# A change to a kernel

A Trainium2 kernel in raw Bass. Each change is traced through the code before it is run; then its result is given, and at the end why.

## The inputs

From the reference program:

~~~python
D_MODEL = 1024
BATCH = 1
SEQ = 512
DEPTH = 2
HEAD_DIM = 64
FOX_HEADS = 6
DIFF_HEADS = 4
DIFF_QK_DIM = 32
DIFF_V_DIM = 64
DSA_HEADS = 6
DSA_KV_DIM = 64
IDX_HEADS = 4
IDX_DIM = 64
DSA_TOPK = 256
ROPE_THETA = 500000.0
ROPE_FRACTION = 4
Q_BLOCK = 128
NORM_EPS = 1e-6
FFN_HIDDEN = -(-8 * D_MODEL // (3 * 256)) * 256
MIX_WIDTH = FOX_HEADS * HEAD_DIM + DIFF_HEADS * DIFF_V_DIM + DSA_HEADS * HEAD_DIM
SPLIT_SIZES = (
    FOX_HEADS * HEAD_DIM,
    FOX_HEADS * HEAD_DIM,
    FOX_HEADS * HEAD_DIM,
    FOX_HEADS,
    DIFF_HEADS * 2 * DIFF_QK_DIM,
    DIFF_HEADS * 2 * DIFF_QK_DIM,
    DIFF_HEADS * DIFF_V_DIM,
    DSA_HEADS * HEAD_DIM,
    DSA_KV_DIM,
    DSA_KV_DIM,
    IDX_HEADS * IDX_DIM,
    IDX_DIM,
    IDX_HEADS,
)
IN_WIDTH = sum(SPLIT_SIZES)
GRID_W = 64
CTX_LEN = 256
ROPE_THETA_2 = 10000.0
A_HEADS = 8
A_KV_HEADS = 2
A_WINDOW = 128
A_BLOCK = 128
B_HEADS = 8
B_Q_LORA = 384
B_KV_LORA = 256
B_NOPE = 64
B_ROPE = 32
B_V = 64
B_BLOCK = 128
def setup_inputs(seed=0):
    out = dict(first_inputs(seed))
    for name, value in second_inputs(seed + 1).items():
        if name != "x":
            out[name + "_2"] = value
    return out
def setup_inputs(seed=0):
    import zlib
    import numpy as np
    out = dict(_drawn_inputs(seed))
    spreads = {}
    factors = {'attn_norm': 4.018,
     'fox_qn': 8.0,
     'fox_kn': 8.0,
     'diff_qn': 8.0,
     'diff_kn': 8.0,
     'diff_lk1': 4.837,
     'diff_lq2': 2.741,
     'diff_subln': 8.0,
     'dsa_qn': 8.0,
     'dsa_kn': 8.0,
     'ffn_norm': 4.813,
     'ctx_2': 3.185,
     'ada_b_2': 8.0,
     'norm_g_2': 8.0,
     'a_sink_2': 8.0,
     'b_q_norm_g_2': 8.0,
     'b_w_uq_2': 5.306,
     'b_kv_norm_g_2': 8.0,
     'c_rpb_2': 8.0}
    for name, (base, spread) in spreads.items():
        noise = np.random.default_rng([zlib.crc32(name.encode()), seed]).standard_normal(out[name].shape)
        drawn = base * np.exp(spread * noise) if base else spread * noise
        out[name] = __import__('jax').numpy.asarray(drawn.astype(out[name].dtype))
    for name, factor in factors.items():
        out[name] = (out[name] * factor).astype(out[name].dtype)
    return out
~~~

## The kernel

This version passes the check below. Parts that the changes do not touch are left out, as marked.

~~~python
from contextlib import ExitStack
import numpy as np
import concourse.bass as bass
from concourse import mybir
F32 = mybir.dt.float32
F32R = mybir.dt.float32r
ALU = mybir.AluOpType
ACT = mybir.ActivationFunctionType
AX = mybir.AxisListType
ds = bass.ds
P = 128
DM = 1024
KD = DM // P
S = 512
CTX = 256
DEPTH = 2
EPS = 1e-6
# ... lines 18 to 20 left out
NT = S // P
# ... lines 22 to 43 left out
ROW_AT = {}
# ... lines 45 to 53 left out
CONST_AT = {}
# ... lines 55 to 58 left out
CONST_W = _n
# ... lines 60 to 62 left out
        lo, hi = CONST_AT[name]
# ... lines 64 to 97 left out
    def add(self, counts, times=1):
        for k, v in counts.items():
            self[k] = self[k] + v * times
    def at(self, counts, i):
        b = Base(self)
        for k, v in counts.items():
            b[k] = self[k] + i * v
        return b
class Chain:
    def __init__(self, sem):
        self.sem, self.n = sem, 1
    def step(self, ins):
        self.n = self.n + 1
        return ins.then_inc(self.sem, 1)
    def wait(self, e):
        if self.n != 1:
            e.wait_ge(self.sem, self.n)
def build_program(nc, I, consts, out):
    ctx = ExitStack()
    with ctx:
        BASE, END = 16512, 229344
        off = [BASE]
        def at(name, shape, dt, offset):
            size = int(np.prod(shape[1:])) * 4
            assert offset + size <= END, (name, offset + size)
            return nc.alloc_sbuf_tensor_at(name, shape, dt, offset=offset)
# ... lines 124 to 130 left out
        cols = fixed("cols", [P, 127])
        rows_l = fixed("rows_l", [P, ROW_W])
        cond = fixed("cond", [P, KD, 2])
        mod = fixed("mod", [P, DEPTH, 24, 2])
        ones = fixed("ones", [P, P])
        stat = fixed("stat", [P, 32])
        lam = fixed("lam", [P, 8])
        eps_col = fixed("eps_col", [P, 1])
# ... lines 139 to 145 left out
        w_raw = [at(f"w_raw{i}", [P, 2048], F32, W0 + 8192 * i) for i in range(2)]
        w_high = [at(f"w_high{i}", [P, 2048], F32R, W0 + 16384 + 8192 * i) for i in range(2)]
        w_low = [at(f"w_low{i}", [P, 2048], F32R, W0 + 32768 + 8192 * i) for i in range(2)]
        X0 = W0 + 49152
        x_t = at("x_t", [P, KD, S], F32, X0)
        R = X0 + KD * S * 4
        xc_t = at("xc_t", [P, KD, CTX], F32, R)
        R2 = R + KD * CTX * 4
# ... lines 154 to 198 left out
        x_rows = at("x_rows", [P, NT, DM], F32, R + 49152)
# ... lines 200 to 208 left out
        B1 = R2 + 49152
# ... lines 210 to 225 left out
        k_c = at("k_c", [P, NA, DM], F32, B1 + 16384)
        v_c = at("v_c", [P, NA, DM], F32, B1 + 40960)
        zc_out = at("zc_out", [P, 2, S], F32, B1 + 65536)
# ... lines 229 to 238 stand in the diff
        q_high = at("q_high", [P, 2, NA, P], F32R, W0 + 24576)
        k_high = at("k_high", [P, 2, NA, P], F32R, W0 + 40960)
# ... lines 241 to 254 left out
        pad_rows = at("pad_rows", [CH, 16, 128], F32, PJ_END + 24576)
        ps = ctx.enter_context(nc.psum_tensor("ps", [P, 8, 512], F32))
# ... lines 257 to 262 stand in the diff
            sems[name] = ctx.enter_context(nc.semaphore(name))
            return sems[name]
        class Signals:
            pass
        sig = Signals()
        sig.x_loaded = semaphore("x_loaded")
        sig.x_half0 = semaphore("x_half0")
        sig.x_half1 = semaphore("x_half1")
        sig.consts = semaphore("consts")
        sig.pad_done = semaphore("pad_done")
        sig.pad_store = semaphore("pad_store")
        sig.out_stored = semaphore("out_stored")
        sig.out_scaled = semaphore("out_scaled")
        sig.w_high_done = semaphore("w_high_done")
        sig.w_low_done = semaphore("w_low_done")
        sig.w_used = semaphore("w_used")
        sig.bank_done = semaphore("bank_done")
        sig.evac_act = semaphore("evac_act")
        sig.evac_vec = semaphore("evac_vec")
        sig.sq_ready = semaphore("sq_ready")
        sig.sq_added = semaphore("sq_added")
        sig.ctx_copied = semaphore("ctx_copied")
        sig.gate_scaled = semaphore("gate_scaled")
        sig.silu_scaled = semaphore("silu_scaled")
        sig.sum_step = semaphore("sum_step")
        sig.root_ready = semaphore("root_ready")
        sig.inv_ready = semaphore("inv_ready")
        sig.full_ready = semaphore("full_ready")
        sig.part_high = semaphore("part_high")
        sig.part_low = semaphore("part_low")
        sig.ctx_part = semaphore("ctx_part")
        sig.staged_ready = semaphore("staged_ready")
        sig.qk_bank = semaphore("qk_bank")
        sig.qk_ready = semaphore("qk_ready")
        sig.scores_ready = semaphore("scores_ready")
        sig.max_ready = semaphore("max_ready")
        sig.probs_ready = semaphore("probs_ready")
        sig.probs_turned = semaphore("probs_turned")
        sig.turned_ready = semaphore("turned_ready")
        sig.turned_second = semaphore("turned_second")
        sig.sum_inverse = semaphore("sum_inverse")
        sig.o_ready = semaphore("o_ready")
        sig.o_done = semaphore("o_done")
        sig.eps_ready = semaphore("eps_ready")
        sig.parts_squared = semaphore("parts_squared")
        sig.parts_summed = semaphore("parts_summed")
        sig.parts_rooted = semaphore("parts_rooted")
        sig.parts_ready = semaphore("parts_ready")
        sig.gate_signed = semaphore("gate_signed")
        sig.gate_logs = semaphore("gate_logs")
        sig.gate_ready = semaphore("gate_ready")
        sig.gates_summed = semaphore("gates_summed")
        sig.gate_copied = semaphore("gate_copied")
        sig.gate_low = semaphore("gate_low")
        sig.idx_rotated = semaphore("idx_rotated")
        sig.z_store0 = semaphore("z_store0")
        sig.z_store1 = semaphore("z_store1")
        sig.z_load0 = semaphore("z_load0")
        sig.silu_ready = semaphore("silu_ready")
        sig.prod_ready = semaphore("prod_ready")
        sig.bias_load0 = semaphore("bias_load0")
        sig.bias_load1 = semaphore("bias_load1")
        sig.bias_masked = semaphore("bias_masked")
        sig.pool_prep = semaphore("pool_prep")
        sig.mod_ready = semaphore("mod_ready")
        sig.side_landed = semaphore("side_landed")
        sig.ada_landed0 = semaphore("ada_landed0")
        sig.ada_landed1 = semaphore("ada_landed1")
        sig.ada_half = semaphore("ada_half")
        sig.ada_added = semaphore("ada_added")
        sig.ada_done = semaphore("ada_done")
# ... lines 334 to 339 stand in the diff
        sig.idx_copied = semaphore("idx_copied")
        sig.idx_scores = semaphore("idx_scores")
        sig.idx_relu = semaphore("idx_relu")
        sig.idx_used = semaphore("idx_used")
        sig.combined = semaphore("combined")
        sig.inverse_wide = semaphore("inverse_wide")
        sig.qk_high = semaphore("qk_high")
        sig.wide_ready = semaphore("wide_ready")
        sig.o_scaled = semaphore("o_scaled")
        sig.fold_ready = semaphore("fold_ready")
        sig.fold_taken = semaphore("fold_taken")
        sig.pair_squared = semaphore("pair_squared")
        sig.pair_summed = semaphore("pair_summed")
        sig.pair_rooted = semaphore("pair_rooted")
        sig.pair_inverse = semaphore("pair_inverse")
        sig.pair_wide = semaphore("pair_wide")
        sig.pair_done = semaphore("pair_done")
        sig.keep_ready = semaphore("keep_ready")
        sig.half_scored = semaphore("half_scored")
        sig.sink_ready = semaphore("sink_ready")
        sig.sink_exp = semaphore("sink_exp")
        sig.rope_staged = semaphore("rope_staged")
        sig.keys_staged = semaphore("keys_staged")
        sig.pair_staged = semaphore("pair_staged")
        names = list(sems)
        landed = [ctx.enter_context(nc.semaphore(f"w_landed{i}")) for i in range(2)]
        vec_chain, act_chain, pool_chain, pe_chain, sp_chain = (
            ctx.enter_context(nc.semaphore(n)) for n in ("vec_steps", "act_steps", "pool_steps", "pe_steps", "sp_steps"))
# ... lines 368 to 370 left out
        def cst(name):
            lo, hi = CONST_AT[name]
            return con[:, lo:hi]
        ident = cst("ident")
        def load_piece(e, B, j, src, nk, ncols):
            e.wait_ge(sig.w_low_done, B["piece"] + j + 1)
            dst = w_raw[j % 2][:, 0:nk * ncols].rearrange("p (k c) -> p k c", k=nk)
            e.dma_start(dst, src).then_inc(landed[j % 2], 16)
        def cut_high(e, B, j, size):
            e.wait_ge(landed[j % 2], B["pair"] * 16 + 16 * (j // 2 + 1))
            e.wait_ge(sig.w_used, B["piece"] + j + 1)
            e.activation(w_high[j % 2][:, 0:size], w_raw[j % 2][:, 0:size], ACT.Copy).then_inc(sig.w_high_done, 1)
        def cut_low(e, B, j, size):
# ... lines 384 to 389 stand in the diff
        def claim(e, bank):
            if bank in bank_free:
                name, value = bank_free[bank]
                e.wait_ge(sems[name], value)
        def release(bank, B, taken):
            name, k = taken
            bank_free[bank] = (name, B[name] + k)
        def three(e, dst, wh, wl, hh, hl, stationary, start, stop):
            for a, (w, h) in enumerate(((wh, hh), (wh, hl), (wl, hh))):
                lhs, rhs = (w, h) if stationary == "w" else (h, w)
                mm = e.matmul(dst, lhs, rhs, start=start and a == 0, stop=stop and a == 2)
            return mm
        def keep_warm(e, bank, n):
            for _ in range(n):
                e.matmul(ps[:, bank, 0:3 * P], ident_r[:], band_r[:], start=True, stop=True)
        class Stage:
            counts = {}
            paced = 0
            chase = False
            aside = False
            joined = False
            late = ()
            def sync(self, e, B, L, ch):
                pass
            scalar = vector = gpsimd = tensor = sync
        class Product(Stage):
            ring = 8
            def __init__(self, mode, src, groups, kts, width, hi, lo, evac, tokens=S, k_at=0, paced=0, joined=False):
# ... lines 418 to 421 left out
                self.spill = mode == "feat" and tokens > S
                self.all_banks = self.tiles * (2 if self.spill else 1)
# ... lines 424 to 429 stand in the diff
                self.counts = {k: v * groups for k, v in self.per.items()}
                if self.pieces % 2 == 0:
# ... lines 432 to 436 left out
            def bank(self, i, n):
                return (self.first_bank + i * self.all_banks + n) % self.ring
# ... lines 439 to 461 left out
            def sync(self, e, B, L, ch):
                for b, i, odd in self.each(B):
                    at_k = 0
                    for j, nk in enumerate(self.kts):
                        load_piece(e, b, j + odd, self.src(L, i, at_k, nk), nk, self.width)
                        at_k += nk
            def cuts(self, e, B, i, odd, cut):
                for j in range(1, self.pieces):
                    if not (i == 0 and j <= self.early):
# ... lines 471 to 476 stand in the diff
                    self.cuts(e, b, i, odd, cut_high)
                    self.evac.scalar(e, b, L, self, i, ch)
            def vector(self, e, B, L, ch):
                for b, i, odd in self.each(B):
                    self.cuts(e, b, i, odd, cut_low)
                    self.evac.vector(e, b, L, self, i, ch)
            def beside(self, e, B, L, i, j, n):
                pass
            def tensor(self, e, B, L, ch):
# ... lines 486 to 488 left out
                for b, i, odd in self.each(B):
                    k0, width = self.k_at, self.columns(i)
                    for j, nk in enumerate(self.kts):
                        need_piece(e, b, j + odd)
                        wh = w_high[(j + odd) % 2][:, 0:nk * width].rearrange("p (k c) -> p k c", k=nk)
# ... lines 494 to 564 left out
            def __init__(self, c, heads, width, at_, gains, turn):
                self.c, self.heads, self.width, self.at, self.gains, self.turn = c, heads, width, at_, gains, turn
# ... lines 567 to 605 left out
            def sync(self, e, B, L, ch):
                for b, i, odd in self.each(B):
                    for j in range(2):
                        if not (self.norm.opens and i == 0):
                            self.load(e, b, L, i, j)
# ... lines 611 to 774 left out
            def turn(self, e, ch, x, heads, width):
                half = width // 8
                cs, sn = (bc(cst(f"{f}{width}").rearrange("p (t d) -> p t d", t=NT).unsqueeze(2), [P, NT, heads, half]) for f in ("cos", "sin"))
                tmps = [rope_tmp[:, n, 0:NT * heads * half].rearrange("p (t h d) -> p t h d", t=NT, h=heads) for n in range(4)]
                return rotate(e, ch, x[:, :, :, 0:half], x[:, :, :, half:2 * half], cs, sn, tmps)
# ... lines 780 to 872 left out
            def __init__(self, dst, scale=1.0, view=lambda a: a):
                self.dst, self.scale, self.view = dst, scale, view
# ... lines 875 to 894 left out
            def vector(self, e, B, L, st, i, ch):
                self.share(e, B, L, st, i, 1)
        class RowsOut(CopyOut):
            def __init__(self, dst):
                super().__init__(lambda i, m, t0: dst(i, m))
# ... lines 900 to 917 left out
            def __init__(self, gate=None, follow=None):
                self.gate, self.follow = gate, follow
# ... lines 920 to 942 left out
            def __init__(self, k0, buf):
                self.k0, self.buf = k0, buf
# ... lines 945 to 962 left out
            def __init__(self, k0):
                self.k0 = k0
                g = VEC_AT["b_q_norm_g_2"]
                self.gain = lambda c: cols[:, g + c:g + c + 1]
# ... lines 967 to 970 left out
                return {"sq_ready": st.tiles, "sq_added": n, "part_high": st.all_banks, "part_low": st.all_banks}
            def taken(self, st, r):
                return "part_low", r + 1
            def squared(self, c):
                return lat_squares[:, c % 2, :] if self.added(c) else lat_sum[:, self.GROUP[c], :]
# ... lines 976 to 1009 left out
            def __init__(self, group, dst, view=lambda a: a):
                super().__init__(dst, view=view)
                self.group = group
# ... lines 1013 to 1019 left out
            def __init__(self, *args, **kw):
                super().__init__(*args, **kw)
                self.counts.update({"sum_step": 1, "root_ready": 1, "inv_ready": 1})
# ... lines 1023 to 1053 left out
            def __init__(self, *args, **kw):
                super().__init__(*args, **kw)
                self.counts["side_landed"] = 16 * self.pieces
# ... lines 1057 to 1134 left out
        class GatedOut(Evac):
# ... lines 1136 to 1144 left out
            def scalar(self, e, B, L, st, i, ch):
# ... lines 1146 to 1148 left out
                for m in range(2):
                    e.wait_ge(sig.prod_ready, B["prod_ready"] + m + 1)
                    e.activation(act_hi[:, i * 2 + m, :], gated[:, m, :], ACT.Copy).then_inc(sig.part_high, 1)
            def gpsimd(self, e, B, L, st, i, ch):
                for m in range(2):
                    e.wait_ge(sig.silu_ready, B["silu_ready"] + m + 1)
                    e.tensor_tensor(gated[:, m, :], gated[:, m, :], inv_wide[:], ALU.mult).then_inc(sig.silu_scaled, 1)
            def gates(self, e, B, st, i):
                for m in range(2):
                    self.need(e, B, st, m)
                    e.wait_ge(sig.part_low, B["part_low"])
                    e.tensor_tensor(gated[:, m, :], ps[:, st.bank(i, m), :], inv_wide[:], ALU.mult).then_inc(sig.gate_scaled, 1)
            def products(self, e, B, st, i):
                for m in range(2):
                    e.wait_ge(sig.silu_scaled, B["silu_scaled"] + m + 1)
                    self.need(e, B, st, 2 + m)
                    e.tensor_tensor(gated[:, m, :], ps[:, st.bank(i, 2 + m), :], gated[:, m, :], ALU.mult).then_inc(sig.prod_ready, 1)
                for m in range(2):
                    e.wait_ge(sig.part_high, B["part_high"] + m + 1)
# ... lines 1168 to 1176 stand in the diff
                self.paced = paced
                self.pieces, self.next_size, self.groups, self.first_bank = len(kts), 2048, 1, 0
# ... lines 1179 to 1184 left out
            def sync(self, e, B, L, ch):
                k = 0
                for j, nk in enumerate(self.kts):
                    load_piece(e, B, j, self.src(L, k, nk), nk, DM)
                    k = k + nk
# ... lines 1190 to 1203 left out
            def vector(self, e, B, L, ch):
                self.all_cuts(e, B, cut_low)
                self.evac.vector(e, B, L, self, 0, ch)
# ... lines 1207 to 1231 left out
            def __init__(self, L, name, squares_, size, opens=False):
                self.opens = opens
                self.gain = lambda k: cols[:, VEC_AT[name] + L * KD + k:VEC_AT[name] + L * KD + k + 1]
                self.squares_, self.size = squares_, size
                self.counts = {"part_high": KD, "part_low": KD, "sq_ready": KD, "sq_added": KD - 1}
            def scalar(self, e, B, L, ch):
                def square(k):
                    if k >= 3:
                        e.wait_ge(sig.sq_added, B["sq_added"] + k - 2)
                    dst = square_sum[:] if k == 0 else self.squares_[:, k % 2, :]
                    e.activation(dst, x_t[:, k, :], ACT.Square).then_inc(sig.sq_ready, 1)
# ... lines 1243 to 1252 left out
            def cut_chunk(self, e, B, k):
                e.wait_ge(sig.part_high, B["part_high"] + k + 1)
                e.scalar_tensor_tensor(out=h1_lo[:, k, :], in0=x_t[:, k, :], scalar=self.gain(k), in1=h1_hi[:, k, :].bitcast(F32),
                                       op0=ALU.mult, op1=ALU.subtract).then_inc(sig.part_low, 1)
            def cut_piece(self, e, B):
                cut_low(e, B, 1, self.size)
# ... lines 1259 to 1293 left out
            def __init__(self, src, hi, lo, reverse=False):
                turn = (lambda a: backwards(a)) if reverse else (lambda a: a)
                self.src = lambda k: turn(src[:, k, :])
                self.hi, self.lo = ((lambda k, a=a: a[:, k, :].rearrange("p (r c) -> p r c", c=64) if reverse else a[:, k, :]) for a in (hi, lo))
                self.counts = {"part_high": KD, "part_low": KD}
# ... lines 1299 to 1301 left out
            def vector(self, e, B, L, ch):
                for k in range(KD):
                    e.wait_ge(sig.part_high, B["part_high"] + k + 1)
                    e.tensor_tensor(self.lo(k), self.src(k), self.hi(k).bitcast(F32), ALU.subtract).then_inc(sig.part_low, 1)
        class WideUnit:
            def __init__(self, kind, group, head, chunk, t0, tiles, q, k, value, q_low=None, k_low=None):
                self.q_low, self.k_low = q_low, k_low
                self.kind, self.group, self.head, self.chunk, self.t0, self.tiles = kind, group, head, chunk, t0, tiles
                self.q, self.k, self.value = q, k, value
                self.cols = len(tiles) * P
        class WidePairs(Stage):
            ORDER = (("H0", 0), ("T1", 0), ("T1", 1), ("H0", 1), ("T1", 2), ("H1", 0), ("H0", 2), ("H1", 1), ("T0", 0), ("H1", 2), ("T0", 1), ("T0", 2))
            def __init__(self, units, turns, first_turn, prologue, o_all, vector_banks, grid=False, lows=()):
# ... lines 1315 to 1323 left out
                N, U = len(self.steps), len(units)
# ... lines 1325 to 1371 left out
            def tensor(self, e, B, L, ch):
# ... lines 1373 to 1456 left out
                for s in range(-1, self.N + 1):
# ... lines 1458 to 1465 left out
                    if s in self.mid:
                        self.spare_bank(e, B, ("turn", self.mid[s]))
                        turn(self.mid[s], 7)
                    if 1 <= s:
# ... lines 1470 to 1476 stand in the diff
                    e.wait_ge(sig.qk_bank, B["qk_bank"] + i + 1)
                    if i >= self.prologue and g >= 2:
                        last = max(s for s in range(self.N) if self.unit(s).group == g - 2)
                        e.wait_ge(sig.scores_ready, B["scores_ready"] + last + 1)
# ... lines 1481 to 1487 left out
                    e.activation(dst, src, ACT.Copy).then_inc(sig.qk_high if self.grid else sig.qk_ready, 1)
                def exps(s):
                    n = self.keys(s)
                    if not self.grid:
                        e.wait_ge(sig.max_ready, B["max_ready"] + s + 1)
                    if s >= 2:
                        e.wait_ge(sig.probs_turned, B["probs_turned"] + s - 1)
                    for m in range(2):
                        c = 2 * s + m
                        if self.grid:
                            e.wait_ge(sig.max_ready, B["max_ready"] + c + 1)
# ... lines 1499 to 1676 left out
        VEC_AT, n = {}, 0
# ... lines 1678 to 1686 left out
            def __init__(self, follow):
                self.follow = follow
# ... lines 1689 to 1742 left out
                ch.step(e.tensor_copy(band_r[:, 0:P], cst("before")))
# ... lines 1744 to 1780 left out
            def __init__(self, kind, group, n, chunk, row0, width, value):
                self.kind, self.group, self.n, self.chunk = kind, group, n, chunk
                self.row0, self.width, self.value = row0, width, value
            def rows(self, m):
                return slice(self.row0 + m * self.width, self.row0 + (m + 1) * self.width)
        class CausalPairs(Stage):
            AHEAD, SETS = 2, 3
            ROUND_STEPS = 30
            def __init__(self):
# ... lines 1790 to 1804 left out
                N, U = len(self.steps), len(self.units)
# ... lines 1806 to 1832 left out
            def bank(self, s, m):
                return 2 * (s % self.SETS) + m
# ... lines 1835 to 2106 left out
            def vector(self, e, B, L, ch):
                for c in range(2):
                    self.copy(e, B, c)
# ... lines 2110 to 2119 left out
            def gain(self, k, v):
                return mod[:, self.l, KD + k, v:v + 1]
            def shift(self, k, v):
                return mod[:, self.l, k, v:v + 1]
            def squared(self, k, t0, nt):
                return mod_sum[:, t0:t0 + nt] if k == 0 else mod_squares[self.l][:, k % 2, t0:t0 + nt]
# ... lines 2126 to 2132 left out
            def cut_piece(self, e, B):
                pass
# ... lines 2135 to 2207 left out
        class ModGain(Stage):
# ... lines 2209 to 2211 left out
            def vector(self, e, B, L, ch):
                e.wait_ge(sig.ada_taken, B["ada_taken"])
# ... lines 2214 to 2219 left out
                e.scalar_tensor_tensor(out=m, in0=m, scalar=1.0, in1=bc(g, [P, DEPTH, KD, 2]), op0=ALU.add, op1=ALU.mult).then_inc(sig.mod_ready, 1)
        class Rotary2(Stage):
            counts = {"combined": 1}
            aside = True
            def __init__(self, parts, tmp):
                self.parts, self.tmp = parts, tmp
            def vector(self, e, B, L, ch):
                for n, (x, h, pr, f) in enumerate(self.parts):
                    cs, sn = (bc(cst(g + f).rearrange("p (t d) -> p t d", t=NT).unsqueeze(2), [P, NT, h, pr]) for g in ("cos", "sin"))
                    tmps = [self.tmp[:, i, :, 0:h * pr].rearrange("p t (h d) -> p t h d", h=h) for i in range(4)]
                    ins = rotate(e, ch, x[:, :, :, :, 0], x[:, :, :, :, 1], cs, sn, tmps)
# ... lines 2231 to 2312 stand in the diff
        def down_rows(L, k, nk):
            w = I["w_down"][ds(L, 1), ds(k * P, nk * P), :]
# ... lines 2315 to 2322 left out
        def layer_one(L):
            attention, ffn = gains[L]
            last = L == DEPTH - 1
# ... lines 2326 to 2381 left out
        def grid_units():
            units, turns, first_turn, lows = [], [], [], []
            whole = [(t, 0, NT, None) for t in range(NT)]
            for p in range(CH // 2):
# ... lines 2386 to 2395 left out
                units.append(WideUnit("grid", p, 2 * p, p, 0, whole, q, k, value, q_low, k_low))
            return (units, turns, first_turn, 3), lows
# ... lines 2398 to 2404 stand in the diff
            from_in("tok", QA, 512, CopyOut(lambda i, m, t0: qkv_a[:, m, 0:512], HD ** -0.5), tokens=ALL, paced=KD),
            KeysIn("tok", None, 1, [4, 4], 288, h2_hi, h2_lo, CopyOut(lambda i, m, t0: qkv_a[:, m, 512:800]), tokens=ALL, joined=True),
# ... lines 2407 to 2416 left out
            Product("tok", lambda L, g, k0, nk: by_k(I["b_w_ukv_2"][0], k0, nk, ds(g * 512, 512)), 2, [2], 512, lat_hi, lat_lo,
                    InvertedOut(1, lambda i, m, t0: kvx[:, m, 4 * i:4 * i + 4, 0:128].rearrange("p h (s d) -> p h s d", s=2)[:, :, ::-1, :],
                            view=lambda a: a.rearrange("p (h s d) -> p h s d", h=4, s=2)), tokens=ALL, k_at=3, joined=True),
            window_mla,
# ... lines 2421 to 2438 stand in the diff
                b.warm = 14
# ... lines 2440 to 2442 left out
        products = [s for stages in layers + [block_two] for s in stages if isinstance(s, Product)]
        for a, b in zip(products, products[1:]):
            a.next_size = b.first_size
# ... lines 2446 to 2451 stand in the diff
                e.wait_ge(sems[n], B[n])
        def run(e, engine, ch, barrier=True):
# ... lines 2454 to 2458 left out
            def play(e, B, L, stages, before):
                for s in stages:
                    f, used = METHODS[engine](s)
                    if used:
                        if barrier and before and not s.joined:
                            paced = engine == "tensor" and s.paced > 0
                            chase = engine in ("scalar", "tensor", "gpsimd") and s.chase
# ... lines 2466 to 2470 left out
                            ch.wait(e)
# ... lines 2472 to 2487 left out
                   "gpsimd": method("gpsimd", lambda s: s.gpsimd)}
# ... lines 2489 to 2504 stand in the diff
            run(sp, "sync", Chain(sp_chain), barrier=False)
# ... lines 2506 to 2509 left out
        def _(dve):
            dve.memset(stat[:], 0.0).then_inc(sig.w_low_done, 2)
# ... lines 2512 to 2516 left out
        def _(pool):
            pool.memset(lam[:], 0.0).then_inc(sig.w_used, 2)
# ... lines 2519 to 2533 left out
    consts = nc.dram_tensor("tables", (P, CONST_W), F32, kind="ExternalInput").ap()
# ... lines 2535 to 2538 left out
~~~

## The check

Each version is built for the chip and then run in the instruction-level simulator with its race detector on. The run must end, and the outputs must be finite and agree with the reference within bounds. A version can fail by a data race, a semaphore race, a deadlock, NaN or inf, wrong values, a read of memory that it has not written, or a refusal by the build. The simulator fills memory that was never written with NaN and refuses most reads of bytes that still belong to an earlier tile.

## Change 1, to the kernel above

~~~diff
--- before.py
+++ after.py
@@ -229,10 +229,14 @@
         bias2 = [at(f"bias2_{i}", [P, 2, 16, 64], F32, (R, R2 + 16384)[i]) for i in range(2)]
         oc_hi = at("oc_hi", [P, KD, S], F32R, B1)
         oc_lo = at("oc_lo", [P, KD, S], F32R, B1 + 16384)
-        x_gained = at("x_gained", [P, KD, S], F32, R2)
-        out_squares = at("out_squares", [P, 2, S], F32, R2 + 16384)
-        out_sum = at("out_sum", [P, S], F32, R2 + 20480)
-        out_inv = at("out_inv", [P, NT], F32, R2 + 22528)
+        gate_first = at("gate_first", [P, DM], F32, B1 + 68352 + 1920)
+        gate_row = at("gate_row", [P, DM], F32, R)
+        final_row = at("final_row", [P, DM], F32, R + 4096)
+        out_rows = at("out_rows", [P, NT, DM], F32, R2)
+        out_squares = at("out_squares", [P, S], F32, R2 + 16384)
+        out_sum = at("out_sum", [P, 2 * NT], F32, R2 + 18432)
+        out_base = at("out_base", [P, NT], F32, R2 + 18464)
+        out_inv = at("out_inv", [P, NT], F32, R2 + 18496)
         o_all3 = at("o_all3", [P, KD, S], F32, R2)
         probs_t2, probs_t3 = ([at(f"probs_t{n}_{i}", [P, 2 * ALL], F32, base + 24576 + 6144 * i) for i in range(2)] for n, base in ((2, B1 + 19200), (3, R2)))
         probs2, probs3 = ([at(f"probs{n}_{i}", [P, 2 * ALL], F32, base + 36864 + 6144 * i) for i in range(2)] for n, base in ((2, B1 + 19200), (3, R2)))
@@ -257,6 +261,7 @@
         flat = ps[:].rearrange("p b c -> p (b c)")
         mod_full = at("mod_full", [P, 2, ALL], F32, B1 + 18432)
         z_dram = nc.dram_tensor("z_scratch", [P, KD, ALL], F32).ap()
+        gate_dram = nc.dram_tensor("gate_scratch", [KD, P], F32).ap()
         pad_dram = nc.dram_tensor("bias_scratch", [CH, 16, 128], F32).ap()
         sems = {}
         def semaphore(name):
@@ -334,6 +339,9 @@
         sig.ada_taken = semaphore("ada_taken")
         sig.cond_ready = semaphore("cond_ready")
         sig.x_turned = semaphore("x_turned")
+        sig.w_gated = semaphore("w_gated")
+        sig.gate_stored = semaphore("gate_stored")
+        sig.gate_landed = semaphore("gate_landed")
         sig.x_copied = semaphore("x_copied")
         sig.idx_staged = semaphore("idx_staged")
         sig.idx_turned = semaphore("idx_turned")
@@ -384,6 +392,13 @@
             e.wait_ge(sig.w_high_done, B["piece"] + j + 1)
             e.tensor_tensor(w_low[j % 2][:, 0:size], w_raw[j % 2][:, 0:size],
                                 w_high[j % 2][:, 0:size].bitcast(F32), ALU.subtract).then_inc(sig.w_low_done, 1)
+        def gate_piece(e, B, j, row, rows_landed):
+            e.wait_ge(sig.gate_landed, B["gate_landed"] + 16 * rows_landed)
+            e.wait_ge(landed[j % 2], B["pair"] * 16 + 16 * (j // 2 + 1))
+            w = w_raw[j % 2][:].rearrange("p (k c) -> p k c", k=2)
+            e.tensor_tensor(w, w, row[:].unsqueeze(1).to_broadcast([P, 2, DM]), ALU.mult).then_inc(sig.w_gated, 1)
+        def need_gated(e, B, n):
+            e.wait_ge(sig.w_gated, B["w_gated"] + n)
         def need_piece(e, B, j):
             e.wait_ge(sig.w_low_done, B["piece"] + j + 3)
         bank_free = {}
@@ -424,6 +439,7 @@
                 self.pieces = len(kts)
                 self.next_size, self.first_size, self.first_bank = 2048, kts[0] * width, 0
                 self.early, self.warm = 0, 0
+                self.gates_next = False
                 self.per = {"piece": self.pieces, "pair": 0, "w_high_done": self.pieces, "w_low_done": self.pieces,
                             "w_used": self.pieces, "bank_done": self.all_banks - 1}
                 self.per.update(evac.counts(self))
@@ -471,6 +487,10 @@
                         cut(e, B, j + odd, self.kts[j] * self.columns(i))
                 size = self.next_size if i == self.groups - 1 else self.kts[0] * self.columns(i + 1)
                 if size:
+                    if self.gates_next and i == self.groups - 1:
+                        if cut is cut_low:
+                            gate_piece(e, B, self.pieces + odd, gate_first, 1)
+                        need_gated(e, B, 1)
                     cut(e, B, self.pieces + odd, size)
             def scalar(self, e, B, L, ch):
                 for b, i, odd in self.each(B):
@@ -1168,9 +1188,7 @@
                     e.tensor_tensor(act_lo[:, i * 2 + m, :], gated[:, m, :], act_hi[:, i * 2 + m, :].bitcast(F32),
                                     ALU.subtract).then_inc(sig.part_low, 1)
         class WideProduct(Product):
-            guest, by_halves = None, False
-            def bank(self, i, n):
-                return 2 * (n % 4) + n // 4 if self.by_halves else super().bank(i, n)
+            guest = None
             def __init__(self, src, kts, hi, lo, evac, paced=0):
                 self.mode, self.src, self.kts, self.hi, self.lo, self.evac = "feat", src, kts, hi, lo, evac
                 self.tiles, self.spill, self.tokens, self.width, self.all_banks = KD, False, S, DM, KD
@@ -1470,7 +1488,8 @@
                         values(s - 1)
                     if s in self.ends:
                         wide(self.ends[s])
-                keep_warm(e, 0, 14)
+                if not self.grid:
+                    keep_warm(e, 0, 14)
             def scalar(self, e, B, L, ch):
                 def copy_turned(i, bank):
                     _, g, dst, _, rows_, n, _, kind = self.turns[i]
@@ -2231,82 +2250,113 @@
                     if n < len(self.parts) - 1:
                         ch.step(ins)
                 ins.then_inc(sig.combined, 1)
-        class Finish(Stage):
-            chase = True
-            SUM_BANK = 7
-            counts = {"sq_ready": KD, "sq_added": KD - 1, "part_high": KD, "sum_step": 1, "root_ready": 1, "inv_ready": 1,
-                      "x_turned": NT, "x_copied": NT // 2, "out_scaled": NT // 2, "out_stored": 16 * NT}
-            def gain(self, k):
-                a = VEC_AT["final_g_2"] + k
-                return cols[:, a:a + 1]
-            def squared(self, k):
-                return out_sum[:] if k == 0 else out_squares[:, k % 2, :]
-            def cut_chunk(self, e, B, k):
-                if k:
-                    e.wait_ge(sig.sq_ready, B["sq_ready"] + k + 1)
-                    if k > 1:
-                        e.wait_ge(sig.sq_added, B["sq_added"] + k - 1)
-                    e.tensor_tensor(out_sum[:], out_sum[:], self.squared(k), ALU.add).then_inc(sig.sq_added, 1)
-            def cut_piece(self, e, B):
-                pass
-            def scaled(self, e, B, t):
-                e.wait_ge(sig.x_turned, B["x_turned"] + t + 1)
-                src = ps[:, 2 * t:2 * t + 2, :]
-                dst = x_rows[:, t, :].rearrange("p (h c) -> p h c", h=2)
-                if t % 2 == 0:
-                    e.tensor_scalar(dst, src, out_inv[:, t:t + 1], None, ALU.mult).then_inc(sig.x_copied, 1)
-                else:
-                    e.activation(dst, src, ACT.Copy, scale=out_inv[:, t:t + 1]).then_inc(sig.out_scaled, 1)
+        class GateOut(Stage):
+            aside = joined = True
+            def sync(self, e, B, L, ch):
+                e.wait_ge(sig.ada_taken, B["ada_taken"])
+                e.dma_start(gate_dram.rearrange("k p -> p k"), mod[:, 1, 16:24, 0], allow_slow_non_contiguous=True).then_inc(sig.gate_stored, 16)
+        def across(row):
+            return bass.AP(row.tensor, 0, [[0, P], [1, DM]])
+        class GateIn(Stage):
+            aside = joined = True
+            def sync(self, e, B, L, ch):
+                e.wait_ge(sig.gate_stored, B["gate_stored"] + 16)
+                e.wait_ge(sig.evac_vec, B["evac_vec"])
+                e.dma_start(gate_first[:], across(gate_dram)).then_inc(sig.gate_landed, 16)
+        class GateAhead(Stage):
+            aside = joined = True
+            def vector(self, e, B, L, ch):
+                gate_piece(e, B, 1, gate_row, 3)
+        class RowsProduct(WideProduct):
+            PIECES = 4
+            def __init__(self, src, hi, lo):
+                self.src, self.hi, self.lo = src, hi, lo
+                self.pieces, self.next_size, self.groups, self.first_bank = self.PIECES, 0, 1, 0
+                self.paced, self.all_banks, self.first_size = KD, 2 * NT, 2 * DM
+                self.counts = {"piece": self.pieces, "pair": self.pieces // 2, "w_high_done": self.pieces,
+                               "w_low_done": self.pieces, "w_used": self.pieces - 1}
+            def sync(self, e, B, L, ch):
+                for j in range(self.pieces):
+                    if j == 3:
+                        e.wait_ge(sig.max_ready, B["max_ready"] - 8)
+                        e.wait_ge(sig.gate_stored, B["gate_stored"] + 16)
+                        e.dma_start(gate_row[:], across(gate_dram)).then_inc(sig.gate_landed, 16)
+                        e.dma_start(final_row[:], across(I["final_g_2"])).then_inc(sig.gate_landed, 16)
+                    load_piece(e, B, j, self.src(L, 2 * j, 2), 2, DM)
+                for t in range(NT):
+                    e.wait_ge(sig.x_copied, B["x_copied"] + t + 1)
+                    e.wait_ge(sig.out_scaled, B["out_scaled"] + t + 1)
+                    e.dma_start(out[0, t * P:(t + 1) * P, :], out_rows[:, t, :]).then_inc(sig.out_stored, 16)
+                e.wait_ge(sig.out_stored, B["out_stored"] + 16 * NT)
+            def half(self, t, h):
+                return out_rows[:, t, 512 * h:512 * h + 512]
+            def need_half(self, e, B, t, h):
+                e.wait_ge(sig.x_turned, B["x_turned"] + 2 * t + h + 1)
             def scalar(self, e, B, L, ch):
+                def square(t, h):
+                    self.need_half(e, B, t, h)
+                    e.activation(out_squares[:], ps[:, 2 * t + h, :], ACT.Square, accum_out=out_sum[:, 2 * t + h:2 * t + h + 1]).then_inc(sig.sq_ready, 1)
+                for j in range(1, self.pieces):
+                    need_gated(e, B, j + 1)
+                    cut_high(e, B, j, 2 * DM)
                 e.activation(stat[:, 0:1], eps_col[:, 0:1], ACT.Sqrt)
-                for k in range(KD):
-                    e.wait_ge(sig.evac_vec, B["evac_vec"] - KD + k + 1)
-                    if k >= 3:
-                        e.wait_ge(sig.sq_added, B["sq_added"] + k - 2)
-                    e.activation(self.squared(k), x_t[:, k, :], ACT.Square).then_inc(sig.sq_ready, 1)
-                    e.activation(x_gained[:, k, :], x_t[:, k, :], ACT.Copy, scale=self.gain(k)).then_inc(sig.part_high, 1)
-                e.wait_ge(sig.sum_step, B["sum_step"] + 1)
-                e.activation(out_inv[:], ps[:, self.SUM_BANK, 0:NT], ACT.Sqrt, scale=1.0 / DM, bias=eps_col[:, 0:1]).then_inc(sig.root_ready, 1)
-                e.wait_ge(sig.inv_ready, B["inv_ready"] + 1)
-                for t in (1, 3):
-                    self.scaled(e, B, t)
+                square(0, 0)
+                for t in range(NT):
+                    square(t, 1)
+                    e.wait_ge(sig.sq_added, B["sq_added"] + t + 1)
+                    e.wait_ge(sig.sq_ready, B["sq_ready"] + 2 * t + 2)
+                    e.activation(out_inv[:, t:t + 1], out_sum[:, 2 * t + 1:2 * t + 2], ACT.Sqrt, scale=1.0 / DM,
+                                 bias=out_base[:, t:t + 1]).then_inc(sig.root_ready, 1)
+                    if t < NT - 1:
+                        square(t + 1, 0)
+                    e.wait_ge(sig.inv_ready, B["inv_ready"] + t + 1)
+                    e.activation(self.half(t, 1), self.half(t, 1), ACT.Copy, scale=out_inv[:, t:t + 1]).then_inc(sig.out_scaled, 1)
             def vector(self, e, B, L, ch):
-                e.wait_ge(sig.root_ready, B["root_ready"] + 1)
-                e.reciprocal(out_inv[:], out_inv[:]).then_inc(sig.inv_ready, 1)
-                e.wait_ge(sig.inv_ready, B["inv_ready"] + 1)
-                for t in (0, 2):
-                    self.scaled(e, B, t)
+                def gain(t, h):
+                    self.need_half(e, B, t, h)
+                    ch.step(e.tensor_tensor(self.half(t, h), ps[:, 2 * t + h, :], final_row[:, 512 * h:512 * h + 512], ALU.mult))
+                gate_piece(e, B, 2, gate_row, 3)
+                cut_low(e, B, 1, 2 * DM)
+                cut_low(e, B, 2, 2 * DM)
+                gate_piece(e, B, 3, gate_row, 3)
+                cut_low(e, B, 3, 2 * DM)
+                for t in range(NT):
+                    gain(t, 0)
+                    e.wait_ge(sig.sq_ready, B["sq_ready"] + 2 * t + 1)
+                    e.tensor_scalar(out_base[:, t:t + 1], out_sum[:, 2 * t:2 * t + 1], 1.0 / DM, EPS, ALU.mult, ALU.add).then_inc(sig.sq_added, 1)
+                    gain(t, 1)
+                    e.wait_ge(sig.root_ready, B["root_ready"] + t + 1)
+                    ch.wait(e)
+                    e.reciprocal(out_inv[:, t:t + 1], out_inv[:, t:t + 1]).then_inc(sig.inv_ready, 1)
+                    e.wait_ge(sig.inv_ready, B["inv_ready"] + t + 1)
+                    e.tensor_scalar(self.half(t, 0), self.half(t, 0), out_inv[:, t:t + 1], None, ALU.mult).then_inc(sig.x_copied, 1)
             def tensor(self, e, B, L, ch):
-                def turn(k, tiles):
-                    e.wait_ge(sig.part_high, B["part_high"] + k + 1)
-                    for t in tiles:
-                        bank = 2 * t + k // 4
-                        if k % 4 == 0:
-                            claim(e, bank)
-                        mm = e.transpose(ps[:, bank, (k % 4) * P:(k % 4 + 1) * P], x_gained[:, k, t * P:(t + 1) * P], ident)
-                        if k == KD - 1:
+                for bank in range(2 * NT):
+                    t, h = bank // 2, bank % 2
+                    if bank == 6:
+                        e.wait_ge(sig.o_done, B["o_done"])
+                    if bank == 7:
+                        e.wait_ge(sig.wide_ready, B["wide_ready"])
+                    for c in range(4):
+                        e.matmul(ps[:, bank, c * P:(c + 1) * P], x_t[:, 4 * h + c, t * P:(t + 1) * P], ident, start=c == 0, stop=False)
+                for j in range(self.pieces):
+                    need_piece(e, B, j)
+                    wh = w_high[j % 2][:].rearrange("p (k c) -> p k c", k=2)
+                    wl = w_low[j % 2][:].rearrange("p (k c) -> p k c", k=2)
+                    last = j == self.pieces - 1
+                    for bank in range(2 * NT):
+                        t, h = bank // 2, bank % 2
+                        half, tokens = slice(512 * h, 512 * h + 512), slice(t * P, (t + 1) * P)
+                        for kk in range(2):
+                            k = 2 * j + kk
+                            if bank == 0:
+                                e.wait_ge(sig.part_low, B["part_low"] - KD + k + 1)
+                            mm = three(e, ps[:, bank, :], wh[:, kk, half], wl[:, kk, half],
+                                       self.hi[:, k, tokens], self.lo[:, k, tokens], "h", False, last and kk == 1)
+                        if last:
                             mm.then_inc(sig.x_turned, 1)
-                for k in range(4):
-                    turn(k, range(NT))
-                for k in range(4, KD - 1):
-                    turn(k, range(NT - 1))
-                claim(e, self.SUM_BANK)
-                e.wait_ge(sig.sq_added, B["sq_added"] + KD - 1)
-                for t in range(NT):
-                    mm = e.matmul(ps[:, self.SUM_BANK, t:t + 1], out_sum[:, t * P:(t + 1) * P], ones[:, 0:1], start=True, stop=True)
-                mm.then_inc(sig.sum_step, 1)
-                release(self.SUM_BANK, B, ("root_ready", 1))
-                turn(KD - 1, range(NT - 1))
-                for k in range(4, KD):
-                    turn(k, (NT - 1,))
-            def sync(self, e, B, L, ch):
-                for t in range(NT):
-                    if t % 2 == 0:
-                        e.wait_ge(sig.x_copied, B["x_copied"] + t // 2 + 1)
-                    else:
-                        e.wait_ge(sig.out_scaled, B["out_scaled"] + t // 2 + 1)
-                    e.dma_start(out[0, t * P:(t + 1) * P, :], x_rows[:, t, :]).then_inc(sig.out_stored, 16)
-                e.wait_ge(sig.out_stored, B["out_stored"] + 16 * NT)
+                    if not last:
+                        mm.then_inc(sig.w_used, 1)
         def by_k(w, k0, nk, cols_, l=None):
             w = w if l is None else w[ds(l, 1)].rearrange("a k c -> (a k) c")
             return w[k0 * P:(k0 + nk) * P, cols_].rearrange("(k p) c -> p k c", p=P)
@@ -2398,7 +2448,6 @@
         window_mla = WidePairs(*window_mla_units(), o_all2, {"window": 1, "mla": 2})
         pairs_, lows = grid_units()
         grid = WidePairs(*pairs_, o_all3, {"grid": 1}, grid=True, lows=lows)
-        finish = Finish()
         block_two = [
             context, ModGain(),
             mod_norms[0],
@@ -2421,18 +2470,18 @@
             Split(o_all2, o2_hi, o2_lo),
             Product("feat", lambda L, g, k0, nk: by_k(I["ab_out_w_2"][0], k0, nk, ds(g * 512, 512)), 2, [4, 4], 512, o2_hi, o2_lo,
                     AddOut(0, follow=mod_norms[1]), tokens=ALL, paced=KD),
+            GateOut(),
             mod_norms[1],
             from_in("feat", 3 * DM, 512, SiluOut(0, zc_out), w="c_in_w_2", groups=2, paced=KD),
-            BiasAhead(),
+            BiasAhead(), GateIn(),
             from_in("tok", 0, 512, CopyOut(lambda i, m, t0: q_c[:, m, ds(i * 512, 512)], HD ** -0.5), w="c_in_w_2", groups=2, joined=True),
             from_in("tok", DM, 512, CopyOut(lambda i, m, t0: k_c[:, m, ds(i * 512, 512)]), w="c_in_w_2", groups=2, tokens=ALL, joined=True),
             from_in("tok", 2 * DM, 512, CopyOut(lambda i, m, t0: v_c[:, m, ds(i * 512, 512)]), w="c_in_w_2", groups=2, tokens=ALL, joined=True),
             grid,
+            GateAhead(),
             Split(o_all3, oc_hi, oc_lo, reverse=True),
-            WideProduct(lambda L, k, nk: by_k(I["c_out_w_2"][0], k, nk, slice(0, DM)), [2] * 4, oc_hi, oc_lo, AddOut(1, follow=finish), paced=KD),
-            finish,
+            RowsProduct(lambda L, k, nk: by_k(I["c_out_w_2"][0], k, nk, slice(0, DM)), oc_hi, oc_lo),
         ]
-        block_two[-2].by_halves = True
         for a, b in zip(block_two, block_two[1:]):
             if isinstance(a, ModNorm):
                 b.first_bank, b.early = (1, 3)[a.l], 1
@@ -2446,6 +2495,7 @@
             if b.joined:
                 b.first_bank = (a.first_bank + a.groups * a.all_banks) % a.ring
         products[-1].next_size = 0
+        products[-2].gates_next = True
         STREAM = ("piece", "pair", "w_high_done", "w_low_done", "w_used")
         def enter(e, B, before, but=()):
             for n in sorted({n for s in before for n, v in s.counts.items() if v and n not in STREAM + but}):
@@ -2489,16 +2539,16 @@
         PIPELINED = ("qk_bank", "scores_ready", "max_ready", "probs_ready", "probs_turned", "turned_ready", "o_ready", "o_done")
         HEAD_START = 16
         SIGNALS = {
-            "sync": ["consts", "x_half0", "x_half1", "side_landed", "ada_landed0", "ada_landed1", "out_stored"],
+            "sync": ["consts", "x_half0", "x_half1", "side_landed", "ada_landed0", "ada_landed1", "out_stored", "gate_stored", "gate_landed"],
             "scalar": ["x_loaded", "out_scaled", "turned_second", "o_done", "sq_ready", "root_ready", "part_high", "qk_ready", "qk_high", "probs_ready", "parts_squared", "parts_rooted", "gate_logs", "gate_copied", "z_store0",
                        "z_store1", "silu_ready", "cond_ready", "idx_copied", "idx_relu", "evac_act", "ctx_part", "ctx_copied", "wide_ready", "fold_ready", "pair_rooted", "sink_exp"],
             "vector": ["eps_ready", "parts_summed", "parts_ready", "gate_signed", "gate_ready", "gate_low", "idx_rotated", "idx_staged", "ada_taken", "ada_half", "ada_added", "inv_ready", "full_ready", "part_low", "gate_scaled", "max_ready", "turned_ready", "sum_inverse",
-                       "prod_ready", "x_copied", "mod_ready", "idx_used", "combined", "evac_vec", "keys_staged", "pair_inverse", "pair_done", "keep_ready", "sink_ready"],
+                       "prod_ready", "x_copied", "w_gated", "mod_ready", "idx_used", "combined", "evac_vec", "keys_staged", "pair_inverse", "pair_done", "keep_ready", "sink_ready"],
             "tensor": ["ada_done", "bank_done", "sum_step", "qk_bank", "scores_ready", "probs_turned", "o_ready", "gates_summed",
                        "x_turned", "idx_turned", "idx_scores", "inverse_wide", "pair_summed", "pair_wide", "half_scored"],
             "gpsimd": ["sq_added", "silu_scaled", "staged_ready", "bias_masked", "pool_prep", "o_scaled", "pair_squared", "pair_staged", "rope_staged", "fold_taken"],
         }
-        assert sorted(sum(SIGNALS.values(), [])) == sorted(n for n in names if not n.startswith(("w_", "bias_load", "z_load", "pad_")))
+        assert sorted(sum(SIGNALS.values(), [])) == sorted(n for n in names if not n.startswith(("w_high", "w_low", "w_used", "bias_load", "z_load", "pad_")))
         block = ctx.enter_context(nc.Block())
         @block.sync
         def _(sp):
~~~

### Trace

1. Hunks in order.
- Tiles: `x_gained` goes. `gate_first` (B1+70272), `gate_row` (R), `final_row` (R+4096), `out_rows` (R2) and small `out_*` tiles arrive.
- `gate_dram` and semaphores `w_gated`, `gate_stored`, `gate_landed` are added.
- `gate_piece` multiplies a weight piece by the gate row, and `need_gated` waits for it. `cuts` gains a branch under `gates_next`.
- `WideProduct` loses `by_halves`. The grid loses its closing `keep_warm(e, 0, 14)`.
- `Finish` is replaced by `GateOut`, `GateIn`, `GateAhead`, `RowsProduct`.
- The stage list, `products[-2].gates_next`, `SIGNALS` and its assert change.

2. Algebra. `GateOut` stores `mod[:, 1, 16:24, 0]` through `gate_dram.rearrange("k p -> p k")`, so DRAM element 128k+p is the gate of feature 128k+p. `across` gives `[[0, P], [1, DM]]`, the row on all partitions. Multiplying weight column c by gate c equals gating the product. Identity matmuls put x_t transposed in the same banks, so the sum is x + gate·(Wᵀo).

3. PSUM bits. For each bank, `start=c == 0` clears the 2 KiB bank and writes columns 0–127. With c=1,2,3 the bits are clear, so those matmuls overwrite. All 512 columns are then set, and each `three(..., False, ...)` adds. The Trainium skill's PSUM page states this rule; no second clear touches a bank. Shapes: stationary [128,128], moving [128,512], output one bank.

4. Is gate data landed before use? `GateIn` waits `gate_stored` B+16, then loads `gate_first`. `gate_piece(..., gate_first, 1)` waits B+16. The later two loads share `gate_landed`; could their increments meet the first wait? They come after `load_piece` j=2, which waits `w_low_done` at piece+3, the low cut of piece 0. That cut follows the first gate multiplication on the vector queue. So only 16 can be in flight at that wait. The others wait for 48, the full sum of all three loads. Closed.

5. Can the sync queue stall for ever? `GateIn` waits `evac_vec` at B before issuing q's loads. The vector's `cuts` of the preceding product needs q's piece 0 before its evacuation. A circle would need SiluOut to raise `evac_vec`. Its body is left out; its visible signal (`z_store0`) belongs to scalar, so nothing printed makes the circle. For AddOut(0), the next piece belongs to the SiluOut product, loaded before `GateIn`.

6. Weight pieces in RowsProduct. `w_gated` grows 1 (piece 0, in v_c), 2 (`GateAhead`, piece 1), 3, 4. Scalar waits for 2, 3, 4 in `need_gated(e, B, j + 1)`: written as j+1 with j=1,2,3. Vector runs gate 2, cut 1, cut 2, gate 3, cut 3. Gate 2 needs load 2, which needs cut 0: done. Cut 2 needs high cut 2, which waits `w_used` B+3, tensor's use of piece 0. Gate 3 needs load 3, which waits `w_low_done` B+4, cut 1: done. Piece 1's high cut overlays the grid's `q_high` (W0+24576). Scalar reaches it after Split, whose barrier follows the grid. No cycle and no early overwrite.

7. `gate_row` and `final_row` fill R..R+8192, exactly `bias2_0` (2·16·64·4 = 8192 bytes). The grid has CH//2 units of 4 tiles; with 8 pairs there are 32 steps and 64 `max_ready` counts, since `c = 2 * s + m`. `max_ready` B−8 means steps 0–27, units 0–6, have had their maxima. Unit 7 would use the other bias buffer. Bias is consumed before the maximum. The indexing line is left out; the number fits alternating buffers.

8. Bank freedom. Banks 6 and 7 wait `o_done` and `wide_ready` at B. Banks 0–5 carry scores and turned probabilities; tensor must have the last probabilities and turned copies before its last value matmuls, on the same queue. The removed `keep_warm(e, 0, 14)` overwrote bank 0 at that point already. The grid's bank map is left out, so this rests on that data dependence.

9. `out_rows` overlays `o_all3` (R2, 16384 bytes). The first `gain` waits `x_turned`, which follows all eight `part_low` waits; each `part_low` follows `part_high`, so both Split readers are done. `out_squares` onward overlays `bias2_1`, finished with the grid.

10. Output arithmetic. For t=0: square(0,0) accumulates into column 0, vector forms sum/1024+EPS after `sq_ready` +1, scalar takes Sqrt after `sq_added` +1 and its own `sq_ready` +2. Vector does `ch.wait`, reciprocal, waits `inv_ready`, scales half 0. Scalar scales half 1 after `inv_ready`; that increment follows `ch.wait`, covering `gain(t, 1)`. At t=3 the counts are 8, 4, 4 and no further square is issued. The store waits for both halves. Values agree with the norm.

11. `out_squares` is rewritten by scalar with no wait and no reader; the Trainium skill calls ScalarE strict FIFO, and only the accumulator is consumed, after `sq_ready`.

12. Do two engines meet in a bank? `square(t, h)` and `gain(t, h)` both wait the same `x_turned` value and read `ps[:, 2 * t + h, :]`. Nothing orders scalar's read against vector's. The Trainium skill's PSUM page says such reads collide on silicon, even read with read. The accesses do not conflict in data: neither writes. Whether the simulator's detector counts reads against reads is not shown by any printed line. This remains the open risk.

13. Builder points. The assert's new filter lets `w_gated` into the list and still drops `w_high_done`, `w_low_done` and `w_used`; `gate_stored` and `gate_landed` sit under sync. Each operand is legal: one PSUM input per vector instruction, and DMA touches only SBUF and DRAM. `sq_added` is raised by vector, after all earlier waits on it have been met through barriers. `gate_first` ends at W0+197248; W0 is left out, so the limit cannot be formed.

14. Weighing. Dataflow, counts and aliasing close as far as the printed lines show. The riskiest new access is the DMA into R over `bias2_0`, closed by `e.wait_ge(sig.max_ready, B["max_ready"] - 8)`. The unordered pair of PSUM reads is the main doubt; with no write among them, finite and correct outputs are the likelier forecast, with a bank conflict report as the alternative.

Verdict before the run: it passes the check (chance of passing: 63 in 100).

### Result

The version failed with a data race.

~~~text
PsumBankConflict: PSUM bank conflict (core 0): Activation READ(ps) and the earlier DVE READ(ps) both use PSUM bank 0, partitions 0-31, and nothing orders them: the earlier instruction is DVE instruction #1755 and engine Activation is only synchronized with DVE instructions through #1754.
Prior Instruction I-7833 : DVE TensorTensor wait:S[x_turned]>=15 out=[dt.float32@out_rows_157_set:[[4096, 128], [1, 512]]] in=[dt.float32@ps_set:[[4096, 128], [1, 512]], dt.float32@final_row_156_set:[[1024, 128], [1, 512]]] op=AluOpType.mult  update:S[vec_steps]++1
Current Instruction I-3774 : ACT Activation wait:S[x_turned]>=15 out=[dt.float32@out_squares_158_set:[[512, 128], [1, 512]], dt.float32@out_sum_159_set:[[8, 128], [1, 1]]] in=[dt.float32@ps_set:[[4096, 128], [1, 512]], 0, 1, 0] func=ActivationFunctionType.Square  update:S[sq_ready]++1
~~~

## Trying a fix

Step 12 found it: DVE `gain(0, 0)` (#1755) and Activation `square(0, 0)` read bank 0 after only `x_turned>=15`. All eight halves repeat this. `gain(t, h)` must wait for its square's `sq_ready`, count 2t+h+1, which scalar raises before every wait on vector's answer.

~~~diff
--- before.py
+++ after.py
@@ -2314,4 +2314,5 @@
             def vector(self, e, B, L, ch):
                 def gain(t, h):
+                    e.wait_ge(sig.sq_ready, B["sq_ready"] + 2 * t + h + 1)
                     self.need_half(e, B, t, h)
                     ch.step(e.tensor_tensor(self.half(t, h), ps[:, 2 * t + h, :], final_row[:, 512 * h:512 * h + 512], ALU.mult))
~~~

The wait puts each vector read after the scalar read of its bank. Scalar issues both squares of tile t before waiting for `sq_added` t+1, and `square(t + 1, 0)` before waiting for `inv_ready` t+1, so no circle forms. No tile or semaphore total changes. What remains is a fault hidden behind the first, such as the unwaited rewrite of `out_squares`, or an error in the final values; passing is likelier. Chance of passing: 85 in 100.

The patched version failed with a data race.

~~~text
RaceCondition: Single-core race (core 0)
WRITE(out_squares_158) without proper synchronization with prior op WRITE(out_squares_158) which is Activation instruction #1273, but this WRITE is only synchronized with Activation instructions through #1271.
Prior Instruction I-3774 : ACT Activation wait:S[x_turned]>=15 out=[dt.float32@out_squares_158_set:[[512, 128], [1, 512]], dt.float32@out_sum_159_set:[[8, 128], [1, 1]]] in=[dt.float32@ps_set:[[4096, 128], [1, 512]], 0, 1, 0] func=ActivationFunctionType.Square  update:S[sq_ready]++1
Current Instruction I-3776 : ACT Activation wait:S[x_turned]>=16 out=[dt.float32@out_squares_158_set:[[512, 128], [1, 512]], dt.float32@out_sum_159_set+1:[[8, 128], [1, 1]]] in=[dt.float32@ps_set+512:[[4096, 128], [1, 512]], 0, 1, 0] func=ActivationFunctionType.Square  update:S[sq_ready]++1
~~~

### A second try, on top of the first

The first fault is gone: the run passes `square(0, 0)` against `gain(0, 0)` and stops at one it hid. `square(0, 1)` writes `out_squares` (I-3776) while the write of `square(0, 0)` (Activation #1273) is known complete only through #1271. The change gave `out_squares` one [P, S] buffer for all eight squares and put no wait on the scalar engine's own `sq_ready` between the two squares of a tile; queue order, on which step 11 relied, is not accepted by the detector. `square(t, h)` is square number 2t+h+1, so it must first see 2t+h increments. `square(t + 1, 0)` already follows the wait for 2t+2 ahead of Sqrt; each `square(t, 1)` lacks its wait. One line in `square` covers all eight, where a second buffer would only delay the same clash.

~~~diff
--- before.py
+++ after.py
@@ -2295,4 +2295,5 @@
             def scalar(self, e, B, L, ch):
                 def square(t, h):
+                    e.wait_ge(sig.sq_ready, B["sq_ready"] + 2 * t + h)
                     self.need_half(e, B, t, h)
                     e.activation(out_squares[:], ps[:, 2 * t + h, :], ACT.Square, accum_out=out_sum[:, 2 * t + h:2 * t + h + 1]).then_inc(sig.sq_ready, 1)
~~~

Each square now waits for the completion of all earlier squares, which covers the previous writer of `out_squares`. The waited increments come from instructions already issued on the same queue, so no circle arises, and the first wait asks only for the base count. Other rewrites in the stage, of `out_inv` and `out_rows`, stand behind `root_ready`, `inv_ready` or `ch.wait`. The remaining risk is a further hidden race or wrong final values. Chance of passing: 87 in 100.

The patched version passed the check.

The run confirms both waits together; the `square` wait was not tested alone, and the patched version was not run on a chip. Both faults are cured, giving up overlap of each square with its gain and of the two squares of a tile with each other; `square(t + 1, 0)` already had its wait. "a second buffer would only delay the same clash" is false: slots chosen by h would have been covered by the printed wait for 2t+2, with `out_sum` and its neighbours moved.

## Why change 1 failed

The deciding rule is on the Trainium skill's PSUM page: two engines on one bank and quadrant must be ordered, reads included. `Finish` read each output tile in PSUM from one engine alone, after `inv_ready`.

For `out_squares`, queue order is not completion: a rewrite needs a wait on the earlier write.

A chip could be harmed by the first: the page measured overlapping ScalarE and VectorE reads raising `PSUM_COLLISION` with wrong data. `out_squares` has no reader.

The trace in hindsight. Step 12 was sound. It found the pair and cited the page on read against read, but kept it as the open risk because no printed line says whether the detector counts reads against reads. Step 14 is where the judgement failed: "with no write among them" was taken as a reason to forecast a pass. The page's rule is about bank and quadrant, not about a write.

Step 11 also closed too easily, and the second run showed it. Its remark that nothing reads `out_squares` holds, so no value was at stake. But strict FIFO is an issue order, and the skill's vector page shows a same-engine read after a write returning stale data without a wait. The detector asks for completion between two writes as well. Its "with no wait" also holds only for `square(t, 1)`: `square(t + 1, 0)` stood behind the wait for `sq_ready` at 2t+2 ahead of Sqrt.

To carry over. When a change lets two engines use the same PSUM bank and quadrant, to read or to write and at whatever address, check that a completion signal orders the two accesses. A shared wait on the producer does not order the readers. Check too that a scratch tile in SBUF which nothing reads is not rewritten before its earlier write is known complete.
